# Expert-weight phase: weighted pick matrices moved to the scalar engine, span pipeline re-staggered, row turns redistributed between the two phases of each dense quarter

A Trainium2 kernel in raw Bass, reviewed for correctness before it was run.

## The reference

~~~python
import jax, jax.numpy as jnp
from jax import lax
import numpy as np
D_MODEL = 2048
BATCH = 1
SEQ = 256
DEPTH = 1
DEC_BATCH = 1
DEC_SEQ = 256
PAST_LEN = 128
HEAD_DIM = 128
EPS = 1e-6
QBLOCK = 128
GRID_W = 64
A_GROUPS = ((128, 1), (512, 4), (2048, 16))
A_HEADS_PER_GROUP = 4
A_HEADS = A_HEADS_PER_GROUP * len(A_GROUPS)
A_WIDTH = A_HEADS * HEAD_DIM
A_OUT = A_HEADS_PER_GROUP * HEAD_DIM
ROPE_THETA_A = 500000.0
ROT_A = HEAD_DIM // 4
B_Q_HEADS = 8
B_KV_HEADS = 2
B_Q_WIDTH = B_Q_HEADS * HEAD_DIM
B_KV_WIDTH = B_KV_HEADS * HEAD_DIM
ROPE_THETA_B = 10000.0
AXIAL_HALF = HEAD_DIM // 2
IN_SPLITS = (A_WIDTH, A_WIDTH, A_WIDTH, B_Q_WIDTH, B_KV_WIDTH, B_KV_WIDTH, D_MODEL, D_MODEL)
IN_WIDTH = sum(IN_SPLITS)
PEER_HEADS = 8
PEER_NKEYS = 128
PEER_EXPERTS = PEER_NKEYS * PEER_NKEYS
PEER_QDIM = 256
PEER_TOPK = 16
PEER_CHUNK = 128
kernel_name = "hybrid_dilated_axial_peer_encoder"
def rms_norm(x, g):
    xf = x.astype(jnp.float32)
    y = xf * lax.rsqrt(jnp.mean(xf * xf, axis=-1, keepdims=True) + EPS)
    return (y * g.astype(jnp.float32)).astype(x.dtype)
def rope_cos_sin(pos, dim, theta):
    inv = theta ** (-(jnp.arange(0, dim, 2, dtype=jnp.float32) / dim))
    ang = pos.astype(jnp.float32)[:, None] * inv[None, :]
    return jnp.cos(ang), jnp.sin(ang)
def apply_rope(x, cos, sin):
    xf = x.astype(jnp.float32)
    x1, x2 = jnp.split(xf, 2, axis=-1)
    c = cos[None, :, None, :]
    s = sin[None, :, None, :]
    return jnp.concatenate([x1 * c - x2 * s, x2 * c + x1 * s], axis=-1).astype(x.dtype)
def banded_attention(q, k, v, half):
    n, length, nh, dh = q.shape
    nb = -(-length // QBLOCK)
    lp = nb * QBLOCK
    kw = QBLOCK + 2 * half
    qp = jnp.pad(q, ((0, 0), (0, lp - length), (0, 0), (0, 0)))
    kp = jnp.pad(k, ((0, 0), (half, lp - length + half), (0, 0), (0, 0)))
    vp = jnp.pad(v, ((0, 0), (half, lp - length + half), (0, 0), (0, 0)))
    kidx = jnp.arange(nb)[:, None] * QBLOCK + jnp.arange(kw)[None, :]
    kb = kp[:, kidx]
    vb = vp[:, kidx]
    qb = qp.reshape(n, nb, QBLOCK, nh, dh)
    s = jnp.einsum('nbqhd,nbkhd->nbhqk', qb, kb).astype(jnp.float32) * (dh ** -0.5)
    key_pos = kidx - half
    q_pos = jnp.arange(nb)[:, None] * QBLOCK + jnp.arange(QBLOCK)[None, :]
    rel = key_pos[:, None, :] - q_pos[:, :, None]
    key_ok = (key_pos[:, None, :] >= 0) & (key_pos[:, None, :] < length)
    mask = (jnp.abs(rel) <= half) & (key_ok | (q_pos[:, :, None] >= length))
    s = jnp.where(mask[None, :, None], s, -jnp.inf)
    lse = jax.nn.logsumexp(s, axis=-1)
    p = jnp.exp(s - lse[..., None]).astype(v.dtype)
    o = jnp.einsum('nbhqk,nbkhd->nbqhd', p, vb).reshape(n, lp, nh, dh)[:, :length]
    lse = lse.transpose(0, 1, 3, 2).reshape(n, lp, nh)[:, :length]
    return o, lse
def dilated_group(q, k, v, window, dilation):
    bn, length, nh, dh = q.shape
    ls = length // dilation
    half = (window // 2) // dilation
    def to_res(t):
        return t.reshape(bn, ls, dilation, nh, dh).transpose(0, 2, 1, 3, 4).reshape(bn * dilation, ls, nh, dh)
    o, lse = banded_attention(to_res(q), to_res(k), to_res(v), half)
    o = o.reshape(bn, dilation, ls, nh, dh).transpose(0, 2, 1, 3, 4).reshape(bn, length, nh, dh)
    lse = lse.reshape(bn, dilation, ls, nh).transpose(0, 2, 1, 3).reshape(bn, length, nh)
    return o, lse
def gqa_dense_blocked(q, k, v):
    bn, length, hq, dh = q.shape
    hkv = k.shape[2]
    grp = hq // hkv
    nb = length // QBLOCK
    qb = q.reshape(bn, nb, QBLOCK, hkv, grp, dh).transpose(1, 0, 2, 3, 4, 5)
    scale = dh ** -0.5
    def one_block(qblk):
        s = jnp.einsum('bqkgd,bskd->bkgqs', qblk, k).astype(jnp.float32) * scale
        p = jax.nn.softmax(s, axis=-1).astype(v.dtype)
        return jnp.einsum('bkgqs,bskd->bqkgd', p, v)
    o = lax.map(one_block, qb)
    return o.transpose(1, 0, 2, 3, 4, 5).reshape(bn, length, hq * dh)
def peer(h, w_pq, sub_keys, u_emb, v_emb):
    bn, length, d = h.shape
    t = bn * length
    ht = h.reshape(t, d)
    q = (ht @ w_pq).reshape(t, PEER_HEADS, 2, PEER_QDIM // 2)
    s = jnp.einsum('thcd,hcnd->thcn', q, sub_keys).astype(jnp.float32)
    v1, i1 = lax.top_k(s[:, :, 0], PEER_TOPK)
    v2, i2 = lax.top_k(s[:, :, 1], PEER_TOPK)
    cand = (v1[..., :, None] + v2[..., None, :]).reshape(t, PEER_HEADS, PEER_TOPK * PEER_TOPK)
    cv, ci = lax.top_k(cand, PEER_TOPK)
    e = (jnp.take_along_axis(i1, ci // PEER_TOPK, axis=-1) * PEER_NKEYS
         + jnp.take_along_axis(i2, ci % PEER_TOPK, axis=-1))
    g = jax.nn.softmax(cv, axis=-1)
    nc = t // PEER_CHUNK
    sel = PEER_HEADS * PEER_TOPK
    def chunk(args):
        hc, ec, gc = args
        a = jnp.einsum('ckd,cd->ck', u_emb[ec], hc)
        coef = (jax.nn.gelu(a.astype(jnp.float32), approximate=False) * gc).astype(v_emb.dtype)
        return jnp.einsum('ck,ckd->cd', coef, v_emb[ec])
    out = lax.map(chunk, (ht.reshape(nc, PEER_CHUNK, d), e.reshape(nc, PEER_CHUNK, sel),
                          g.reshape(nc, PEER_CHUNK, sel)))
    return out.reshape(bn, length, d).astype(h.dtype)
def encoder_layer(x, g_mix, w_in, qn_a, kn_a, qn_b, kn_b, w_br_a, w_br_b, w_out,
                  g_ffn, w_pq, sub_keys, u_emb, v_emb):
    bn, length, _ = x.shape
    h = rms_norm(x, g_mix)
    proj = h @ w_in
    cuts = [int(c) for c in np.cumsum(IN_SPLITS)[:-1]]
    qa, ka, va, qb, kb, vb, ga, gb = jnp.split(proj, cuts, axis=-1)
    qa = rms_norm(qa.reshape(bn, length, A_HEADS, HEAD_DIM), qn_a)
    ka = rms_norm(ka.reshape(bn, length, A_HEADS, HEAD_DIM), kn_a)
    va = va.reshape(bn, length, A_HEADS, HEAD_DIM)
    cos_a, sin_a = rope_cos_sin(jnp.arange(length), ROT_A, ROPE_THETA_A)
    qa = jnp.concatenate([apply_rope(qa[..., :ROT_A], cos_a, sin_a), qa[..., ROT_A:]], axis=-1)
    ka = jnp.concatenate([apply_rope(ka[..., :ROT_A], cos_a, sin_a), ka[..., ROT_A:]], axis=-1)
    outs, lses = [], []
    for gi, (window, dilation) in enumerate(A_GROUPS):
        hs = slice(gi * A_HEADS_PER_GROUP, (gi + 1) * A_HEADS_PER_GROUP)
        o_g, l_g = dilated_group(qa[:, :, hs], ka[:, :, hs], va[:, :, hs], window, dilation)
        outs.append(o_g)
        lses.append(l_g)
    wts = jax.nn.softmax(jnp.stack(lses, axis=0), axis=0)
    oa = jnp.sum(wts[..., None].astype(va.dtype) * jnp.stack(outs, axis=0), axis=0)
    oa = oa.reshape(bn, length, A_OUT)
    rows = length // GRID_W
    row_ids = jnp.repeat(jnp.arange(rows), GRID_W)
    col_ids = jnp.tile(jnp.arange(GRID_W), rows)
    cos_r, sin_r = rope_cos_sin(row_ids, AXIAL_HALF, ROPE_THETA_B)
    cos_c, sin_c = rope_cos_sin(col_ids, AXIAL_HALF, ROPE_THETA_B)
    def axial(t):
        return jnp.concatenate([apply_rope(t[..., :AXIAL_HALF], cos_r, sin_r),
                                apply_rope(t[..., AXIAL_HALF:], cos_c, sin_c)], axis=-1)
    qb = axial(rms_norm(qb.reshape(bn, length, B_Q_HEADS, HEAD_DIM), qn_b))
    kb = axial(rms_norm(kb.reshape(bn, length, B_KV_HEADS, HEAD_DIM), kn_b))
    vb = vb.reshape(bn, length, B_KV_HEADS, HEAD_DIM)
    ob = gqa_dense_blocked(qb, kb, vb)
    merged = jax.nn.sigmoid(ga) * (oa @ w_br_a) + jax.nn.sigmoid(gb) * (ob @ w_br_b)
    x = x + merged @ w_out
    x = x + peer(rms_norm(x, g_ffn), w_pq, sub_keys, u_emb, v_emb)
    return x
def setup_inputs(seed: int = 0) -> dict:
    key = jax.random.key(seed)
    ks = jax.random.split(key, 16)
    f32 = jnp.float32
    def nrm(k, shape, scale):
        return jax.random.normal(k, shape, f32) * scale
    def gain(k, shape):
        return 1.0 + 0.02 * jax.random.normal(k, shape, f32)
    return {
        "x_prompt": jax.random.normal(ks[0], (BATCH, SEQ, D_MODEL), f32),
        "x_sample": jax.random.normal(ks[1], (DEC_BATCH, DEC_SEQ, D_MODEL), f32),
        "g_mix": gain(ks[2], (DEPTH, D_MODEL)),
        "w_in": nrm(ks[3], (DEPTH, D_MODEL, IN_WIDTH), D_MODEL ** -0.5),
        "qn_a": gain(ks[4], (DEPTH, HEAD_DIM)),
        "kn_a": gain(ks[5], (DEPTH, HEAD_DIM)),
        "qn_b": gain(ks[6], (DEPTH, HEAD_DIM)),
        "kn_b": gain(ks[7], (DEPTH, HEAD_DIM)),
        "w_br_a": nrm(ks[8], (DEPTH, A_OUT, D_MODEL), A_OUT ** -0.5),
        "w_br_b": nrm(ks[9], (DEPTH, B_Q_WIDTH, D_MODEL), B_Q_WIDTH ** -0.5),
        "w_out": nrm(ks[10], (DEPTH, D_MODEL, D_MODEL), D_MODEL ** -0.5),
        "g_ffn": gain(ks[11], (DEPTH, D_MODEL)),
        "w_pq": nrm(ks[12], (DEPTH, D_MODEL, PEER_HEADS * PEER_QDIM), D_MODEL ** -0.5),
        "sub_keys": nrm(ks[13], (DEPTH, PEER_HEADS, 2, PEER_NKEYS, PEER_QDIM // 2), (PEER_QDIM // 2) ** -0.5),
        "u_emb": nrm(ks[14], (DEPTH, PEER_EXPERTS, D_MODEL), D_MODEL ** -0.5),
        "v_emb": nrm(ks[15], (DEPTH, PEER_EXPERTS, D_MODEL), PEER_HEADS ** -0.5),
    }
def reference(x_prompt, x_sample, g_mix, w_in, qn_a, kn_a, qn_b, kn_b, w_br_a, w_br_b, w_out,
              g_ffn, w_pq, sub_keys, u_emb, v_emb):
    y_prompt = x_prompt
    y_sample = x_sample
    for l in range(DEPTH):
        y_prompt = encoder_layer(y_prompt, g_mix[l], w_in[l], qn_a[l], kn_a[l], qn_b[l], kn_b[l],
                                 w_br_a[l], w_br_b[l], w_out[l], g_ffn[l], w_pq[l], sub_keys[l],
                                 u_emb[l], v_emb[l])
        y_sample = encoder_layer(y_sample, g_mix[l], w_in[l], qn_a[l], kn_a[l], qn_b[l], kn_b[l],
                                 w_br_a[l], w_br_b[l], w_out[l], g_ffn[l], w_pq[l], sub_keys[l],
                                 u_emb[l], v_emb[l])
    return (y_prompt, y_sample)
_drawn_inputs = setup_inputs
def setup_inputs(seed=0):
    import zlib
    import numpy as np
    out = dict(_drawn_inputs(seed))
    spreads = {}
    factors = {'g_mix': 5.079, 'qn_a': 7.549, 'kn_a': 6.558, 'qn_b': 8.0, 'kn_b': 8.0, 'g_ffn': 8.0}
    for name, (base, spread) in spreads.items():
        noise = np.random.default_rng([zlib.crc32(name.encode()), seed]).standard_normal(out[name].shape)
        drawn = base * np.exp(spread * noise) if base else spread * noise
        out[name] = __import__('jax').numpy.asarray(drawn.astype(out[name].dtype))
    for name, factor in factors.items():
        out[name] = (out[name] * factor).astype(out[name].dtype)
    return out
~~~

## The kernel before

This version passed the check below.

Parts that the change does not touch are left out, as marked.

~~~python
import numpy as np
import concourse.bass as bass
from concourse import mybir
F32 = mybir.dt.float32
F32R = mybir.dt.float32r
BF16 = mybir.dt.bfloat16
U32 = mybir.dt.uint32
ALU = mybir.AluOpType
ACT = mybir.ActivationFunctionType
AX = mybir.AxisListType
P = 128
D = 2048
KC = D // P
TOK = 256
NT = TOK // P
REQ = 2
BR_A, BR_SLABS = 2, 6
DH = 128
SCALE = DH ** -0.5
EPS = 1e-6
CT = 512
SK = 2
SPC = KC // SK
RING = 4
ROWS = 4
A_HEADS, A_MERGED, A_GROUPS = 12, 4, 3
B_HEADS, B_KV = 8, 2
QKV_CT = 12
GATE_CT = 8
ROT = 16
PH, NKEYS, TOPK = 8, 128, 16
SEL = PH * TOPK
GROUPS = NT * SEL // 8
QUARTERS, QB = 4, NKEYS // 4
BODY = 8
SPAN = 8
ROUNDS = QB // BODY
NEG = -1.0e30
LOWEST = -3.0e38
TILE_ORDER = (0, 3, 1, 4, 2, 5, 9, 10, 11, 6, 7, 8)
N_QK = 9
QK_PAIRS = 5
QK_OPS = 14
SQUARES = 4 * (QK_PAIRS - 1) + NT
N_UNITS = 16
N_OUT = 12
def out_of(u):
    return u // 2 if u < 8 else u - 4
class Counter:
    def __init__(self, sem):
        self.sem, self.n, self.base = sem, 0, 0
    def after(self, eng, ins):
        self.n += 1
        ins.then_inc(self.sem, 1)
        eng.wait_ge(self.sem, self.base + self.n)
def encoder(nc, x, g_mix_b, g_ffn_b, w_in, gains, w_br_a, w_br_b, w_out, w_pq, sub_keys, u_emb, v_emb,
            ident_c, mask_c, rope_a_c, rope_b_c, iota_c, y):
    base = 16512
    place = {}
    def at(name, offset, shape, dtype):
        place[name] = nc.alloc_sbuf_tensor_at(name, [P] + shape, dtype, offset=offset)
        return place[name]
# ... lines 63 to 84 left out
    R_HT = o; o += 32768
    R_RAW = o; o += 49152
    R_OT = o; o += 24576
    R_W = o; o += 16384
    R_SPLIT = o; o += 19968
    R_H2 = o; o += 16384
    R_ROWS = o; o += 32768
# ... lines 92 to 145 left out
    ps = nc.alloc_psum_tensor("ps", [P, 8, 512], F32)
    S = nc.alloc_semaphore
# ... lines 148 to 200 left out
    with block_cm as block:
        @block.sync
        def _(sp):
# ... lines 204 to 237 left out
            for table, q in order:
                blocks = (u_emb, v_emb)[table].rearrange("(b p) d -> p b d", p=P)
                with sp.Fori(0, ROUNDS) as i:
                    for j in range(2 * BODY):
                        sp.wait_ge(lo_ready, i * (2 * BODY) + (table_g0[table, q] + j - RING + 1))
                        sp.dma_start(w[:, j % RING, :, :].rearrange("p k c -> p (k c)").unsqueeze(1),
                                     blocks[:, bass.ds(i * BODY + (QB * q + j // 2), 1), D // 2 * (j % 2):D // 2 * (j % 2 + 1)]
                                     ).then_inc(w_loaded[j % RING], 16)
        @block.gpsimd
        def _(pool):
            pool.wait_ge(consts_in, 96)
            pool.wait_ge(staged, 1)
            def gather(K, j, table):
                pool.wait_ge(used, K * 8 + (8 * GROUPS * table + j + 2))
                pool.tensor_tensor(tick[:, j // 2:j // 2 + 1], iota[:, 0:1], iota[:, 0:1], ALU.add).then_inc(ticked, 1)
                for jj in (j, j + 1):
                    pool.indirect_dma_start(rows[:, jj % ROWS, :], None, (u_emb, v_emb)[table],
                                            bass.IndirectOffsetOnAxis(ap=stage_i[:, jj:jj + 1], axis=0)).then_inc(row_in[jj % ROWS], 16)
            for table in range(2):
                with pool.Fori(0, GROUPS) as i:
# ... lines 258 to 260 left out
        def _(act):
# ... lines 262 to 264 left out
            def split_hi(g_, j):
                act.wait_ge(w_loaded[j % RING], loads(g_, j))
                act.wait_ge(slab_done, g_ + 1)
                act.activation(w_hi[:, j % 2, :, :], w[:, j % RING, :, :], ACT.Copy).then_inc(hi_ready, 1)
            def loads(g_, j):
                return (g_ - (j % RING)) * (16 // RING) + 16
            def stream(ph, evacuate, beside=lambda i, j: None):
                def pair(i, first=False):
                    for c in range(2):
                        for j in range(SPC):
# ... lines 275 to 279 left out
                def out(ct, side):
                    act.wait_ge(slab_done, ct * SPC + (ph["g0"] + SPC + 2))
                    evacuate(ct, side).then_inc(acc_free, 1)
                pair(0, True)
                if ph is phases[0]["qkv"] or ph is phases[1]["qkv"]:
                    with act.Fori(1, A_GROUPS + 1) as i:
                        pair(i)
                    for i in range(A_GROUPS + 1, QKV_CT // 2):
                        pair(i)
                else:
                    with act.Fori(1, ph["pairs"]) as i:
                        pair(i)
                out(2 * ph["pairs"] - 1, 1)
            act.wait_ge(eps_ready, 1)
            def normalise(k):
                for t in range(NT):
                    if t:
                        act.wait_ge(sum_ready, NT * k + t)
                    act.activation(junk[:, :], (xin if k % 2 == 0 else x1)[:, t, :], ACT.Square,
                                   accum_out=stat[:, t:t + 1]).then_inc(sum_ready, 1)
                act.wait_ge(mean_ready, k + 1)
                act.activation(stat[:, 4:6], stat[:, 2:4], ACT.Sqrt).then_inc(root_ready, 1)
                for t in range(NT):
                    for q in range(4):
                        m = k * 8 + t * 4 + q
                        act.wait_ge(turned, m + 1)
                        act.activation(ht_hi[:, 4 * q:4 * q + 4, t * P:(t + 1) * P],
                                       ps[:, 4 + q, :].rearrange("p (k t) -> p k t", k=4), ACT.Copy).then_inc(turn_hi, 1)
            def second_terms(q, i, b):
                act.wait_ge(picks_free, i * BODY + (TOK // SPAN * q + b + 3))
                act.activation(low[b % 2][:, :, :], ps[:, 6 + b % 2, :].rearrange("p (m a k) -> p a m k", m=SPAN, a=2)[:, 1, :, :],
                               ACT.Copy).then_inc(low_ready, 1)
            def u_blocks(q, b0, count, stored=None):
                g0 = table_g0[0, q] + 2 * b0
                def activate(b, par):
                    act.wait_ge(slab_done, b * 2 + (g0 + 2 + 2))
                    act.activation(coefs[:, q % 2, bass.ds(b + b0, 1), :].rearrange("p a t -> p (a t)"),
                                   ps[:, 4 + par, 0:TOK], ACT.Gelu).then_inc(a_free, 1)
                def blocks(i, first=False):
                    for j in range(2 * BODY):
                        act.wait_ge(u_turned, i * (2 * BODY) + (2 * (QB * q + b0) + j + 1))
                        act.wait_ge(slab_done, i * (2 * BODY) + (g0 + j + 1))
                        act.activation(w_hi[:, j % 2, :, :], ps[:, 2 * (j % 2):2 * (j % 2) + 2, :], ACT.Copy).then_inc(hi_ready, 1)
                        if j % 2 == 0 and not (first and j == 0):
                            if stored and first and j == 2:
                                act.wait_ge(y_half, 16 * stored)
                            activate(i * BODY + (j // 2 - 1), (j // 2 - 1) % 2)
                        if j % 2 and q:
                            second_terms(q - 1, i, j // 2)
                blocks(0, True)
                with act.Fori(1, count // BODY) as i:
                    blocks(i)
                activate(count - 1, 1)
            n = 0
            for r in range(REQ):
                ph = phases[r]
                xr = x[r].rearrange("(t p) d -> p t d", p=P)
                yr = y[r].rearrange("(t p) d -> p t d", p=P)
                enter(act, "act", n)
                act.dma_start(xin[:, :, :], xr).then_inc(x_in, 16)
                act.dma_start(gvec[:, :], g_mix_b).then_inc(g_in, 16)
                act.wait_ge(x_in, 16 * (r + 1))
                normalise(2 * r)
                leave(act, "act"); n += 1
                enter(act, "act", n)
                def squares(i, j):
                    tiles = 2
                    if isinstance(i, int):
                        tiles = (0, 2, 2, 2, 2, 1)[i]
                    if j < 4 or not tiles:
                        return
                    heads = 4 if tiles == 2 else B_KV
                    if j == 4:
                        act.wait_ge(roped, i + QK_PAIRS * r)
                    c, t = (j - 4) // 2, j % 2
                    if c < tiles:
                        for h in range(heads):
                            k = 4 * (j - 4) + h if tiles == 2 else t * heads + h
                            ins = act.activation(sq[:, 4 * (j - 4) + h, :], raw[:, bass.ds(i * 2 + (c - 2), 1), t, h * DH:(h + 1) * DH].rearrange("p a d -> p (a d)"),
                                                 ACT.Square, accum_out=ss[:, k:k + 1])
                        ins.then_inc(squared, 1)
                    if j == 7:
                        n_ = 16 if tiles == 2 else NT * heads
                        act.wait_ge(squared, i * 4 + (SQUARES * r) if tiles == 2 else SQUARES * (r + 1))
                        act.activation(root[:, 0:n_], ss[:, 0:n_], ACT.Sqrt, scale=1.0 / DH, bias=stat[:, 12:13]).then_inc(rooted, 1)
                stream(ph["qkv"], lambda ct, side: act.activation(
                    raw[:, bass.ds(ct, 1), :, :].rearrange("p a t c -> p (a t c)"),
# ... lines 367 to 369 left out
                for u in range(N_QK):
                    act.wait_ge(qk_turned, 9 * r + u + 1)
                    b0 = 4 * (u % 2)
                    if u < 8:
                        act.activation(raw[:, u, :, :], ps[:, b0:b0 + 2, :], ACT.Copy).then_inc(qk_out, 1)
                    else:
                        act.activation(raw[:, u, :, 0:TOK], ps[:, b0, :].rearrange("p (h t) -> p h t", h=2),
                                       ACT.Copy).then_inc(qk_out, 1)
                def exponentials(u):
                    act.wait_ge(sc_max, N_UNITS * r + u + 1)
# ... lines 380 to 389 left out
                def result(u):
                    if u >= 8 or u % 2 == 1:
                        o_ = out_of(u)
                        act.wait_ge(pv_ready, N_OUT * r + o_ + 1)
                        act.activation(ot_hi[:, o_, :], ps[:, 6 + o_ % 2, 0:TOK], ACT.Copy).then_inc(o_hi, 1)
                exponentials(0)
                for u in range(N_UNITS):
# ... lines 397 to 403 left out
                    if u < 8:
                        act.activation(pt[:, o_ % 2, :, t * P:(t + 1) * P],
                                       ps[:, 4:6, :].rearrange("p b c -> p (b c)")[:, 0:768].rearrange("p (k q) -> p k q", k=6),
                                       ACT.Copy).then_inc(pt_ready, 1)
                    else:
                        act.activation(pt[:, o_ % 2, 0:2, :], ps[:, 4, :].rearrange("p (k q) -> p k q", k=2),
                                       ACT.Copy).then_inc(pt_ready, 1)
                    if u:
                        result(u - 1)
# ... lines 413 to 420 left out
                for ct in range(4):
# ... lines 422 to 424 left out
                    act.wait_ge(merged, 4 * r + ct + 1)
                    act.activation(ht_hi[:, 4 * ct:4 * ct + 4, :], m1[:, :, :], ACT.Copy).then_inc(merged_hi, 1)
                leave(act, "act"); n += 1
                enter(act, "act", n)
# ... lines 429 to 438 left out
                for i in range(2 * ph["pq"]["pairs"] * SPC):
                    split_hi(ph["pq"]["g0"] + i, i % RING)
                    if i % SPC == 3 and i > SPC:
# ... lines 442 to 445 left out
                        act.activation(qt[:, 4 * ct:4 * ct + 4, :].rearrange("p a t -> p (a t)"),
                                       ps[:, 2 * (ct % 2):2 * (ct % 2) + 2, :].rearrange("p b c -> p (b c)"),
                                       ACT.Copy).then_inc(acc_free, 1)
                act.wait_ge(slab_done, ph["pq"]["g0"] + SPC * 4 + 2)
                act.activation(qt[:, 12:16, :].rearrange("p a t -> p (a t)"),
                               ps[:, 2:4, :].rearrange("p b c -> p (b c)"), ACT.Copy).then_inc(acc_free, 1)
                for q in range(4):
                    act.wait_ge(sk_turned, 4 * r + q + 1)
                    act.activation(skt[:, 4 * q:4 * q + 4, :].rearrange("p a n -> p (a n)"), ps[:, 4 + q, :],
                                   ACT.Copy).then_inc(sk_out, 1)
                leave(act, "act"); n += 1
                enter(act, "act", n)
                for q in range(8):
                    act.wait_ge(s_ready, 8 * r + q + 1)
                    t, c = q // 4, q % 4
                    act.activation(s[:, t, 4 * c:4 * c + 4, :].rearrange("p a n -> p (a n)"), ps[:, q, :],
                                   ACT.Copy).then_inc(s_out, 1)
                for t in range(NT):
                    if r == 1:
                        u_blocks(0, QB // NT * t, QB // NT)
                    act.wait_ge(shifted, NT * r + t + 1)
                    act.activation(gsel[r][:, t, :], gsel[r][:, t, :], ACT.Exp).then_inc(exped, 1)
                if r == 1:
                    act.wait_ge(sel_turned, 1)
                    act.activation(sel_t[:, 0:2, :].rearrange("p a t -> p (a t)"), ps[:, 6, :], ACT.Copy)
                    act.activation(sel_t[:, 2, :], ps[:, 7, 0:TOK], ACT.Copy)
                leave(act, "act"); n += 1
            yr = [y[r].rearrange("(t p) d -> p t d", p=P) for r in range(REQ)]
            for q in range(QUARTERS):
                enter(act, "act", n)
                if q == 0:
                    act.wait_ge(dots_done, 1)
                    act.activation(coef[:, :, :], dots[:, :, :], ACT.Gelu).then_inc(gelu_done, 1)
                    act.dma_start(acc[:, :, :], yr[0]).then_inc(x1_back, 16)
                if q + 1 < QUARTERS:
                    u_blocks(q + 1, 0, QB, q)
                else:
                    with act.Fori(0, ROUNDS) as i:
                        for b in range(BODY):
                            second_terms(q, i, b)
                leave(act, "act"); n += 1
                enter(act, "act", n)
                g0 = table_g0[1, q]
                def blocks(i):
                    for j in range(2 * BODY):
                        split_hi(i * (2 * BODY) + (g0 + j), j)
                        if j % 2 == 0:
                            act.wait_ge(c_lo_ready, i * BODY + (QB * q + j // 2 + 1))
                            act.activation(c_hi[:, j // 2 % 2, :],
                                           coefs[:, q % 2, bass.ds(i * BODY + j // 2, 1), :].rearrange("p a t -> p (a t)"),
                                           ACT.Copy).then_inc(c_hi_ready, 1)
                with act.Fori(0, ROUNDS - 1) as i:
                    blocks(i)
                act.wait_ge(c_hi_ready, QB * (q + 1) - BODY)
                act.wait_ge(c_lo_ready, QB * (q + 1) - BODY + 2)
                if q:
                    act.wait_ge(y_half, 16 * q)
                act.dma_start(total[q % 2][:, :, :], yr[1]).then_inc(x1_in1, 16)
                blocks(ROUNDS - 1)
                leave(act, "act"); n += 1
                enter(act, "act", n)
                act.wait_ge(total_done, q + 1)
                act.dma_start(yr[1], total[q % 2][:, :, :]).then_inc(y_half, 16)
                leave(act, "act"); n += 1
# ... lines 510 to 514 left out
        def _(dve):
# ... lines 516 to 520 left out
            dve.memset(stat[:, 12:13], EPS).then_inc(eps_ready, 1)
            def split_lo(g_, j):
                dve.wait_ge(hi_ready, g_ + 1)
                dve.tensor_tensor(w_lo[:, j % 2, :, :], w[:, j % RING, :, :], w_hi[:, j % 2, :, :].bitcast(F32),
                                  ALU.subtract).then_inc(lo_ready, 1)
            def turn(K, j, table, t):
                first = table
                n_ = K * 8 + (8 * GROUPS * first + j)
                if j == 0:
                    dve.wait_ge(copied, K + (GROUPS * first + 1))
                    if table:
                        dve.wait_ge(used, n_ + ROWS)
                        dve.tensor_copy(stage_d[:, :], coef[:, :, :].rearrange("p t k -> p (t k)")[:, bass.ds(K * 8, 8)]).then_inc(copied, 1)
                        dve.wait_ge(copied, K + (GROUPS * first + 2))
                row = rows[:, j % ROWS, :]
                dve.wait_ge(row_in[j % ROWS], K * (16 * 8 // ROWS) + (16 * 8 // ROWS * GROUPS * first + 16 * (j // ROWS + 1)))
                if table == 0:
                    dve.tensor_tensor_reduce(out=row, in0=row, in1=h2[0][:, t, :], scale=1.0, scalar=0.0, op0=ALU.mult,
                                             op1=ALU.add, accum_out=stage_d[:, j:j + 1]).then_inc(used, 1)
                else:
                    dve.wait_ge(used, n_ + ROWS)
                    dve.scalar_tensor_tensor(acc[:, t, :], row, stage_d[:, j:j + 1], acc[:, t, :],
                                             ALU.mult, ALU.add).then_inc(used, 1)
                if j in (3, 7):
                    h = j // 4
                    dve.wait_ge(ticked, K * 4 + (4 * GROUPS * first + 2 * h + 2))
                    dve.tensor_copy(stage_i[:, 4 * h:4 * h + 4],
                                    eidx[:, bass.ds(K * 8 + (8 * GROUPS * table + 8 + 4 * h), 4)])
                if j == 7 and table == 0:
                    dve.wait_ge(used, n_ + ROWS + 1)
                    dve.tensor_copy(dots[:, :, :].rearrange("p t k -> p (t k)")[:, bass.ds(K * 8, 8)], stage_d[:, :]).then_inc(copied, 1)
            def split_turned(g_, j):
                dve.wait_ge(hi_ready, g_ + 1)
                dve.tensor_tensor(w_lo[:, j % 2, :, :], ps[:, 2 * (j % 2):2 * (j % 2) + 2, :],
# ... lines 555 to 584 left out
            def normalise(k, src, dst):
                dve.wait_ge(sum_ready, NT * (k + 1))
                dve.tensor_scalar(stat[:, 2:4], stat[:, 0:2], 1.0 / D, EPS, ALU.mult, ALU.add).then_inc(mean_ready, 1)
                dve.wait_ge(mean_ready, k + 1)
                dve.wait_ge(root_ready, k + 1)
                inverse_root(own, stat[:, 2:4], stat[:, 4:6], stat[:, 6:8], stat[:, 8:10])
                for t in range(NT):
                    dve.scalar_tensor_tensor(dst[:, t, :], src[:, t, :], stat[:, 6 + t:7 + t], gvec[:, :],
                                             ALU.mult, ALU.mult).then_inc(normed, 1)
                for t in range(NT):
                    for q in range(4):
# ... lines 596 to 602 left out
            for r in range(REQ):
# ... lines 604 to 635 left out
                def tile_of(i, c):
                    return raw[:, bass.ds(i * 2 + (c - 2), 1), :, :].rearrange("p a t d -> p (a t) d")
                def rotate(first, second, cos, sin, tmp):
                    dve.tensor_tensor(tmp(0), first, cos, ALU.mult)
                    dve.tensor_tensor(tmp(1), second, sin, ALU.mult)
# ... lines 641 to 669 left out
                def maxima(u):
# ... lines 671 to 674 left out
                    if u < 8:
                        own.after(dve, dve.tensor_tensor_reduce(
                            out=prob[:, u % 2, :], in0=ps[:, b0:b0 + 2, :].rearrange("p b c -> p (b c)")[:, 0:768],
                            in1=mask[:, u % 2, :], scale=1.0, scalar=LOWEST, op0=ALU.add, op1=ALU.max, accum_out=ust[:, u, 0:1]))
                        dve.tensor_scalar(ust[:, u, 2:3], ust[:, u, 0:1], -SCALE, None, ALU.mult).then_inc(sc_max, 1)
                    else:
                        own.after(dve, dve.tensor_reduce(ust[:, u, 0:2], ps[:, b0, :].rearrange("p (t k) -> p t k", t=NT), AX.X, ALU.max))
                        dve.tensor_scalar(ust[:, u, 2:4], ust[:, u, 0:2], -SCALE, None, ALU.mult).then_inc(sc_max, 1)
                def rest(u):
                    if u >= 8 or u % 2 == 1:
# ... lines 685 to 690 left out
                for u in range(N_UNITS):
# ... lines 692 to 695 left out
                    if u < 8:
                        own.after(dve, dve.reciprocal(ust[:, u, 6:7], ust[:, u, 4:5]))
                        dve.tensor_scalar(prob[:, u % 2, :], prob[:, u % 2, :], ust[:, u, 6:7], None, ALU.mult).then_inc(p_ready, 1)
                    else:
                        own.after(dve, dve.reciprocal(ust[:, u, 6:8], ust[:, u, 4:6]))
# ... lines 701 to 712 left out
                for ct in range(4):
# ... lines 714 to 717 left out
                    for side in range(2):
# ... lines 719 to 721 left out
                        dve.tensor_tensor((m1, m2)[side][:, :, :].rearrange("p a t -> p (a t)"),
                                          ps[:, 2 * side:2 * side + 2, :].rearrange("p b c -> p (b c)"),
                                          sg[:, KC * side + 4 * ct:KC * side + 4 * ct + 4, :].rearrange("p a t -> p (a t)"),
                                          ALU.mult).then_inc(acc_free, 1)
                    dve.wait_ge(acc_free, 2 + ph["branch"]["a0"] + 2 * ct + 2)
                    dve.tensor_tensor(m1[:, :, :], m1[:, :, :], m2[:, :, :], ALU.add).then_inc(merged, 1)
# ... lines 728 to 752 left out
                for t in range(NT):
# ... lines 754 to 775 left out
                    dve.tensor_tensor(gsel[r][:, t, :].rearrange("p (h k) -> p h k", h=PH), cv[:, :, :],
                                      cv[:, :, 0:1].to_broadcast([P, PH, TOPK]), ALU.subtract).then_inc(shifted, 1)
                    cflat = ci[:, :, :].rearrange("p h k -> p (h k)")
                    pairs_i = topf[:, :, :].rearrange("p (h c) k -> p h c k", c=2)
# ... lines 780 to 804 left out
                    own.after(dve, dve.reciprocal(gsum[:, :], gsum[:, :]))
                    own.after(dve, dve.tensor_tensor(gv, gv, gsum[:, :].unsqueeze(2).to_broadcast([P, PH, TOPK]), ALU.mult))
                if r == 1:
                    dve.drain().then_inc(sel_ready, 1)
                else:
                    dve.tensor_copy(stage_i[:, :], eidx[:, 0:8]).then_inc(staged, 1)
                leave(dve, "dve"); n += 1
            assert taken[0] == NT * SEL
            dve.wait_ge(copied, GROUPS + 1)
            dve.drain().then_inc(dots_done, 1)
            for q in range(QUARTERS):
                enter(dve, "dve", n)
                if q == 0:
                    dve.wait_ge(gelu_done, 1)
                    own.after(dve, dve.tensor_tensor(coef[:, :, :], coef[:, :, :], gsel[0][:, :, :], ALU.mult))
                    own.after(dve, dve.tensor_copy(weight_split[:, 0, :], sel_t[:, 2, :]))
                    own.after(dve, dve.tensor_tensor(weight_split[:, 1, :], sel_t[:, 2, :], weight_split[:, 0, :].bitcast(F32), ALU.subtract))
                    dve.wait_ge(x1_back, 16)
                dense = q + 1 < QUARTERS
                def both_terms(span, c):
                    dve.wait_ge(low_ready, span + (TOK // SPAN * q + 1))
                    term = ps[:, 6 + c, :].rearrange("p (m a k) -> p a m k", m=SPAN, a=2)[:, 0, :, :]
                    dve.tensor_tensor(term, term, low[c][:, :, :], ALU.add).then_inc(summed, 1)
                def weigh(span, c):
                    dve.wait_ge(summed, span + (TOK // SPAN * q + 1))
                    cs = coefs[:, q % 2, :, bass.ds(span * SPAN, SPAN)]
                    weights = ps[:, 6 + c, :].rearrange("p (m a k) -> p a k m", m=SPAN, a=2)[:, 0, :, :]
                    dve.tensor_tensor(cs, cs, weights, ALU.mult).then_inc(weighed, 1)
                def spans(i, first=False):
                    for j in range(BODY):
                        c, span = j % 2, bass.ds(i * (BODY * SPAN) + SPAN * j, SPAN)
                        if dense:
                            split_turned(i * (2 * BODY) + (table_g0[0, q + 1] + 2 * j), 0)
                        dve.wait_ge(picks_free, i * BODY + (TOK // SPAN * q + j + 1))
                        dve.tensor_tensor(match1[:, c, :, :], iota[:, QB * q:QB * (q + 1)].unsqueeze(1).to_broadcast([P, SPAN, QB]),
                                          sel_t[:, 0, span].unsqueeze(2).to_broadcast([P, SPAN, QB]),
                                          ALU.is_equal).then_inc(matched, 1)
                        if not (first and j == 0):
                            both_terms(i * BODY + (j - 1), 1 - c)
                        dve.tensor_tensor(pick2[:, c, :, :], iota[:, :].unsqueeze(1).to_broadcast([P, SPAN, NKEYS]),
                                          sel_t[:, 1, span].unsqueeze(2).to_broadcast([P, SPAN, NKEYS]), ALU.is_equal)
                        dve.wait_ge(matched, i * BODY + (TOK // SPAN * q + j + 1))
                        dve.tensor_tensor(pick1[c][:, :, :, :], match1[:, c, :, :].unsqueeze(1).to_broadcast([P, 2, SPAN, QB]),
                                          weight_split[:, :, span].bitcast(F32).unsqueeze(3).to_broadcast([P, 2, SPAN, QB]),
                                          ALU.mult).then_inc(picks_ready, 1)
                        if not (first and j == 0):
                            weigh(i * BODY + (j - 1), 1 - c)
                        if dense:
                            split_turned(i * (2 * BODY) + (table_g0[0, q + 1] + 2 * j + 1), 1)
                        turn(i + 2 * ROUNDS * q, j, 1, q // 2)
                spans(0, True)
                with dve.Fori(1, ROUNDS) as i:
                    spans(i)
                both_terms(TOK // SPAN - 1, 1)
                weigh(TOK // SPAN - 1, 1)
                leave(dve, "dve"); n += 1
                enter(dve, "dve", n)
                with dve.Fori(0, ROUNDS) as i:
                    for j in range(2 * BODY):
                        split_lo(i * (2 * BODY) + (table_g0[1, q] + j), j)
                        if j % 2 == 0:
                            dve.wait_ge(c_hi_ready, i * BODY + (QB * q + j // 2 + 1))
                            dve.tensor_tensor(c_lo[:, j // 2 % 2, :],
                                              coefs[:, q % 2, bass.ds(i * BODY + j // 2, 1), :].rearrange("p a t -> p (a t)"),
                                              c_hi[:, j // 2 % 2, :].bitcast(F32), ALU.subtract).then_inc(c_lo_ready, 1)
                        else:
                            turn(i + (2 * ROUNDS * q + ROUNDS), j // 2, 1, q // 2)
                leave(dve, "dve"); n += 1
                enter(dve, "dve", n)
                dve.wait_ge(x1_in1, 16 * (q + 1))
                for t in range(NT):
                    for c in range(4):
                        v = total[q % 2][:, t, c * CT:(c + 1) * CT]
                        ins = dve.tensor_tensor(v, ps[:, 4 * t + c, :], v, ALU.add)
                ins.then_inc(total_done, 1)
                leave(dve, "dve"); n += 1
            dve.drain().then_inc(acc_done, 1)
        @block.tensor
        def _(pe):
            pe.wait_ge(consts_in, 96)
            pe.sem_inc(slab_done, 2)
            pe.sem_inc(acc_free, 2)
            for sem in (picks_free, weighed, a_free, c_lo_ready):
                pe.sem_inc(sem, 2)
            def slab(g_, j, ks, form, lhs, b0, first, last):
                hi, lo = lhs
                for part, (wt, other) in enumerate(((w_hi, hi), (w_hi, lo), (w_lo, hi))):
                    if part == 0:
                        pe.wait_ge(hi_ready, g_ + 1)
                    if part == 2:
                        pe.wait_ge(lo_ready, g_ + 1)
                    for kk in range(SK):
                        k = ks + kk
                        start = first and part == 0 and kk == 0
                        stop = last and part == 2 and kk == SK - 1
                        if form == "rows":
                            for t in range(NT):
# ... lines 902 to 928 left out
            def u_blocks(q, between=lambda i, b: None):
                g0 = table_g0[0, q]
                def turn_block(G, j):
                    pe.wait_ge(w_loaded[j % RING], (G + (g0 - j % RING)) * (16 // RING) + 16)
                    pe.wait_ge(lo_ready, G + (g0 - 1))
                    for k in range(8):
                        ins = pe.transpose(ps[:, 2 * (j % 2) + k // 4, k % 4 * P:(k % 4 + 1) * P],
                                           w[:, j % RING, k // 4, k % 4 * P:(k % 4 + 1) * P], ident[:, :])
                    ins.then_inc(u_turned, 1)
                def blocks(i, last=False):
                    for j in range(2 * BODY):
                        if not (last and j == 2 * BODY - 1):
                            turn_block(i * (2 * BODY) + (j + 1), j + 1)
                        c, b = j % 2, j // 2
                        if c == 0:
                            pe.wait_ge(a_free, i * BODY + (QB * q + b + 1))
                        for part, (wt, other) in enumerate(((w_hi, ht_hi), (w_hi, ht_lo), (w_lo, ht_hi))):
                            if part == 0:
                                pe.wait_ge(hi_ready, i * (2 * BODY) + (g0 + j + 1))
                            if part == 2:
                                pe.wait_ge(lo_ready, i * (2 * BODY) + (g0 + j + 1))
                            for k in range(8):
                                ins = pe.matmul(ps[:, 4 + b % 2, 0:TOK], wt[:, j % 2, k // 4, k % 4 * P:(k % 4 + 1) * P],
                                                other[:, 8 * c + k, :], start=(c == 0 and part == 0 and k == 0),
                                                stop=(c == 1 and part == 2 and k == 7))
                        ins.then_inc(slab_done, 1)
                        if c == 0:
                            between(i, b)
                turn_block(0, 0)
                with pe.Fori(0, ROUNDS - 1) as i:
                    blocks(i)
                blocks(ROUNDS - 1, True)
            n = 0
            for r in range(REQ):
                ph = phases[r]
                enter(pe, "pe", n)
                normalise(2 * r, x1)
                leave(pe, "pe"); n += 1
                enter(pe, "pe", n)
                stream(ph["qkv"], "rows")
                leave(pe, "pe"); n += 1
                enter(pe, "pe", n)
                pe.wait_ge(roped, QK_PAIRS * (r + 1) + 1)
                for u in range(N_QK):
                    nh = 4 if u < 8 else 2
                    if u >= 2:
                        pe.wait_ge(qk_out, 9 * r + u - 1)
                    b0 = 4 * (u % 2)
                    for h in range(nh):
                        for t in range(NT):
                            ins = pe.transpose(ps[:, b0 + h // 2, (h % 2) * TOK + t * P:(h % 2) * TOK + (t + 1) * P],
# ... lines 980 to 1074 left out
            for q in range(QUARTERS):
                def products(i, b):
                    c = b % 2
                    pe.wait_ge(picks_ready, i * BODY + (TOK // SPAN * q + b + 1))
                    pe.wait_ge(weighed, i * BODY + (TOK // SPAN * q + b + 1))
                    for m in range(SPAN):
                        ins = pe.matmul(ps[:, 6 + c, 2 * m * QB:2 * (m + 1) * QB], pick2[:, c, m, :], pick1[c][:, :, m, :],
                                        start=True, stop=True)
                    ins.then_inc(picks_free, 1)
                enter(pe, "pe", n)
                if q + 1 < QUARTERS:
# ... lines 1086 to 1095 left out
                with pe.Fori(0, ROUNDS) as i:
                    for j in range(2 * BODY):
                        c, b = j % 2, j // 2
                        for part, (cf, wt) in enumerate(((c_hi, w_hi), (c_lo, w_hi), (c_hi, w_lo))):
                            if part == 0:
                                pe.wait_ge(hi_ready, i * (2 * BODY) + (g0 + j + 1))
                                pe.wait_ge(c_hi_ready, i * BODY + (QB * q + b + 1))
                            if part == 1:
                                pe.wait_ge(c_lo_ready, i * BODY + (QB * q + b + 3))
                            if part == 2:
                                pe.wait_ge(lo_ready, i * (2 * BODY) + (g0 + j + 1))
# ... lines 1107 to 1113 left out
def kernel(**inputs):
# ... lines 1115 to 1139 left out
    args = [nc.dram_tensor(k, v.shape, F32, kind="ExternalInput").ap() for k, v in arrays.items()]
    y = nc.dram_tensor("y", (REQ, TOK, D), F32, kind="ExternalOutput").ap()
# ... lines 1142 to 1145 left out
~~~

## The change

The change relieves the vector engine in the dense expert quarters. The product of match and weight that fills `pick1` moves to the scalar engine, as sixteen Copy activations per span whose per-partition `scale` is a column of `weight_split`. The tensor engine issues `products` after the second half of each block, and the scalar engine takes `second_terms` one block later, so each engine has slack. The gathered-row turns are split unevenly in the dense quarters, by `SPREAD_TURNS` and `V_TURNS`, so that the longer phase of each dense quarter absorbs more of them.

~~~diff
--- before.py
+++ after.py
@@ -34,8 +34,9 @@
 QUARTERS, QB = 4, NKEYS // 4
 BODY = 8
 SPAN = 8
 ROUNDS = QB // BODY
+SPREAD_TURNS, V_TURNS = (48, 48, 48, 32), (16, 16, 16, 32)
 NEG = -1.0e30
 LOWEST = -3.0e38
 TILE_ORDER = (0, 3, 1, 4, 2, 5, 9, 10, 11, 6, 7, 8)
 N_QK = 9
@@ -304,8 +305,18 @@
                         m = k * 8 + t * 4 + q
                         act.wait_ge(turned, m + 1)
                         act.activation(ht_hi[:, 4 * q:4 * q + 4, t * P:(t + 1) * P],
                                        ps[:, 4 + q, :].rearrange("p (k t) -> p k t", k=4), ACT.Copy).then_inc(turn_hi, 1)
+            def picks(q, i, b):
+                c, span = b % 2, i * BODY + (TOK // SPAN * q + b)
+                act.wait_ge(matched, span + 1)
+                act.wait_ge(picks_free, span + 1)
+                for m in range(SPAN):
+                    for a in range(2):
+                        tk = i * (BODY * SPAN) + (SPAN * b + m)
+                        ins = act.activation(pick1[c][:, a, m, :], match1[:, c, m, :], ACT.Copy,
+                                             scale=weight_split[:, a, bass.ds(tk, 1)].bitcast(F32))
+                ins.then_inc(picks_ready, 1)
             def second_terms(q, i, b):
                 act.wait_ge(picks_free, i * BODY + (TOK // SPAN * q + b + 3))
                 act.activation(low[b % 2][:, :, :], ps[:, 6 + b % 2, :].rearrange("p (m a k) -> p a m k", m=SPAN, a=2)[:, 1, :, :],
                                ACT.Copy).then_inc(low_ready, 1)
@@ -323,14 +334,18 @@
                         if j % 2 == 0 and not (first and j == 0):
                             if stored and first and j == 2:
                                 act.wait_ge(y_half, 16 * stored)
                             activate(i * BODY + (j // 2 - 1), (j // 2 - 1) % 2)
+                            if q:
+                                second_terms(q - 1, i, j // 2 - 1)
                         if j % 2 and q:
-                            second_terms(q - 1, i, j // 2)
+                            picks(q - 1, i, j // 2)
                 blocks(0, True)
                 with act.Fori(1, count // BODY) as i:
                     blocks(i)
                 activate(count - 1, 1)
+                if q:
+                    second_terms(q - 1, ROUNDS - 1, BODY - 1)
             n = 0
             for r in range(REQ):
                 ph = phases[r]
                 xr = x[r].rearrange("(t p) d -> p t d", p=P)
@@ -481,8 +496,9 @@
                     u_blocks(q + 1, 0, QB, q)
                 else:
                     with act.Fori(0, ROUNDS) as i:
                         for b in range(BODY):
+                            picks(q, i, b)
                             second_terms(q, i, b)
                 leave(act, "act"); n += 1
                 enter(act, "act", n)
                 g0 = table_g0[1, q]
@@ -829,47 +845,50 @@
                     dve.wait_ge(summed, span + (TOK // SPAN * q + 1))
                     cs = coefs[:, q % 2, :, bass.ds(span * SPAN, SPAN)]
                     weights = ps[:, 6 + c, :].rearrange("p (m a k) -> p a k m", m=SPAN, a=2)[:, 0, :, :]
                     dve.tensor_tensor(cs, cs, weights, ALU.mult).then_inc(weighed, 1)
-                def spans(i, first=False):
-                    for j in range(BODY):
-                        c, span = j % 2, bass.ds(i * (BODY * SPAN) + SPAN * j, SPAN)
-                        if dense:
-                            split_turned(i * (2 * BODY) + (table_g0[0, q + 1] + 2 * j), 0)
-                        dve.wait_ge(picks_free, i * BODY + (TOK // SPAN * q + j + 1))
-                        dve.tensor_tensor(match1[:, c, :, :], iota[:, QB * q:QB * (q + 1)].unsqueeze(1).to_broadcast([P, SPAN, QB]),
-                                          sel_t[:, 0, span].unsqueeze(2).to_broadcast([P, SPAN, QB]),
-                                          ALU.is_equal).then_inc(matched, 1)
-                        if not (first and j == 0):
-                            both_terms(i * BODY + (j - 1), 1 - c)
-                        dve.tensor_tensor(pick2[:, c, :, :], iota[:, :].unsqueeze(1).to_broadcast([P, SPAN, NKEYS]),
-                                          sel_t[:, 1, span].unsqueeze(2).to_broadcast([P, SPAN, NKEYS]), ALU.is_equal)
-                        dve.wait_ge(matched, i * BODY + (TOK // SPAN * q + j + 1))
-                        dve.tensor_tensor(pick1[c][:, :, :, :], match1[:, c, :, :].unsqueeze(1).to_broadcast([P, 2, SPAN, QB]),
-                                          weight_split[:, :, span].bitcast(F32).unsqueeze(3).to_broadcast([P, 2, SPAN, QB]),
-                                          ALU.mult).then_inc(picks_ready, 1)
-                        if not (first and j == 0):
-                            weigh(i * BODY + (j - 1), 1 - c)
-                        if dense:
-                            split_turned(i * (2 * BODY) + (table_g0[0, q + 1] + 2 * j + 1), 1)
-                        turn(i + 2 * ROUNDS * q, j, 1, q // 2)
-                spans(0, True)
-                with dve.Fori(1, ROUNDS) as i:
-                    spans(i)
-                both_terms(TOK // SPAN - 1, 1)
-                weigh(TOK // SPAN - 1, 1)
+                def spans(per, n_turns, K0):
+                    rounds = TOK // SPAN // per
+                    per_turns = n_turns // rounds
+                    with dve.Fori(0, rounds) as i:
+                        k = 0
+                        for j in range(per):
+                            c, span = j % 2, bass.ds(i * (per * SPAN) + SPAN * j, SPAN)
+                            if dense:
+                                split_turned(i * (2 * per) + (table_g0[0, q + 1] + 2 * j), 0)
+                            dve.wait_ge(picks_free, i * per + (TOK // SPAN * q + j + 1))
+                            dve.tensor_tensor(match1[:, c, :, :], iota[:, QB * q:QB * (q + 1)].unsqueeze(1).to_broadcast([P, SPAN, QB]),
+                                              sel_t[:, 0, span].unsqueeze(2).to_broadcast([P, SPAN, QB]), ALU.is_equal)
+                            dve.tensor_tensor(pick2[:, c, :, :], iota[:, :].unsqueeze(1).to_broadcast([P, SPAN, NKEYS]),
+                                              sel_t[:, 1, span].unsqueeze(2).to_broadcast([P, SPAN, NKEYS]),
+                                              ALU.is_equal).then_inc(matched, 1)
+                            if dense:
+                                split_turned(i * (2 * per) + (table_g0[0, q + 1] + 2 * j + 1), 1)
+                            if j:
+                                both_terms(i * per + (j - 1), 1 - c)
+                            while k < (j + 1) * per_turns // per:
+                                turn(i * (per_turns // 8) + (K0 + k // 8), k % 8, 1, q // 2)
+                                if j and k == j * per_turns // per:
+                                    weigh(i * per + (j - 1), 1 - c)
+                                k += 1
+                        both_terms(i * per + (per - 1), 1)
+                        weigh(i * per + (per - 1), 1)
+                K0 = sum(SPREAD_TURNS[:q] + V_TURNS[:q]) // 8
+                spans(2 * BODY if dense else BODY, SPREAD_TURNS[q], K0)
                 leave(dve, "dve"); n += 1
                 enter(dve, "dve", n)
-                with dve.Fori(0, ROUNDS) as i:
-                    for j in range(2 * BODY):
-                        split_lo(i * (2 * BODY) + (table_g0[1, q] + j), j)
+                K0 += SPREAD_TURNS[q] // 8
+                per = QB * 8 // V_TURNS[q]
+                with dve.Fori(0, QB // per) as i:
+                    for j in range(2 * per):
+                        split_lo(i * (2 * per) + (table_g0[1, q] + j), j)
                         if j % 2 == 0:
-                            dve.wait_ge(c_hi_ready, i * BODY + (QB * q + j // 2 + 1))
+                            dve.wait_ge(c_hi_ready, i * per + (QB * q + j // 2 + 1))
                             dve.tensor_tensor(c_lo[:, j // 2 % 2, :],
-                                              coefs[:, q % 2, bass.ds(i * BODY + j // 2, 1), :].rearrange("p a t -> p (a t)"),
+                                              coefs[:, q % 2, bass.ds(i * per + j // 2, 1), :].rearrange("p a t -> p (a t)"),
                                               c_hi[:, j // 2 % 2, :].bitcast(F32), ALU.subtract).then_inc(c_lo_ready, 1)
-                        else:
-                            turn(i + (2 * ROUNDS * q + ROUNDS), j // 2, 1, q // 2)
+                        if (j + 1) % (per // 4) == 0:
+                            turn(i + K0, (j + 1) // (per // 4) - 1, 1, q // 2)
                 leave(dve, "dve"); n += 1
                 enter(dve, "dve", n)
                 dve.wait_ge(x1_in1, 16 * (q + 1))
                 for t in range(NT):
@@ -951,9 +970,9 @@
                                 ins = pe.matmul(ps[:, 4 + b % 2, 0:TOK], wt[:, j % 2, k // 4, k % 4 * P:(k % 4 + 1) * P],
                                                 other[:, 8 * c + k, :], start=(c == 0 and part == 0 and k == 0),
                                                 stop=(c == 1 and part == 2 and k == 7))
                         ins.then_inc(slab_done, 1)
-                        if c == 0:
+                        if c == 1:
                             between(i, b)
                 turn_block(0, 0)
                 with pe.Fori(0, ROUNDS - 1) as i:
                     blocks(i)
~~~

## The check

The check is the build for the chip, then a run in the instruction-level simulator with its race detector on. The run must end, and the outputs must be finite and agree with the reference within bounds. The ways it can end:

A. it passes
B. a data race: two accesses to the same memory (SBUF, PSUM or DRAM) that nothing orders, a PSUM bank conflict among them
C. a semaphore race: a wait that different increments can meet, or an increment or clear that is not ordered with a wait and can change what the wait sees
D. deadlock or hang: instructions wait on each other for ever, whether the build finds the cycle, the simulator stops, or the run times out
E. NaN or inf turns up in an output or on the way
F. wrong values: finite, but they differ from the reference by more than the check allows
G. a read of memory that was never written or still holds another tile's data, or an access out of bounds
H. the build refuses the kernel: no space, an operand or instruction that the hardware rules do not allow, or a check of the builder such as low-precision accumulation
I. the chip stops the program with an error

## The review, before the run

**Dynamic scale operand (least trusted).** `scale=weight_split[:, a, bass.ds(tk, 1)].bitcast(F32)` is a `[P, 1]` fp32 pointer whose address depends on the loop register. The Trainium skill's ScalarE page allows a per-partition pointer scale. Every other scalar pointer in the visible code is static, and `turn` even stages its column through `stage_d`. Dynamic slices of this tensor with `.bitcast(F32)` were already used as tensor operands. No shown rule forbids the new use, but no shown line proves it builds. The largest `tk` is 3*64+63 = 255, in bounds.

**`match1` and `pick2`.** DVE writes both, and `matched` is now incremented on the later one. ACT waits `matched >= span + 1`, then increments `picks_ready` on its sixteenth activation, and PE waits on that. This covers `pick2` transitively. DVE reuses slot `c` after `picks_free >= span + 1`. With the initial 2, that means the products of span-2 are finished, and so ACT's reads of `match1` are too. Safe.

**`pick1`.** ACT waits `picks_free` before overwriting, and PE waits `picks_ready`. Only ACT increments `picks_ready` now. Safe.

**`weight_split`.** DVE writes it in quarter 0 before its first `matched`, and ACT reads it only after that wait. Safe.

**`low` and PSUM banks 6 and 7.** `second_terms(b)` waits for `products(b)`, which waited for `weighed` of b-2, so `low[b % 2]` is free. `both_terms` waits `low_ready` and `weigh` waits `summed`, so ACT and DVE do not meet in one bank. PE meanwhile writes the other bank.

**Counts on ACT.** In a dense quarter `second_terms` runs 7 times in the first body, 8 times in each of three more, and once at the end: 32. `picks` runs 4*8 = 32. At j = 0 of later bodies b is -1, which selects bank 7 and threshold i*8+32q+2, both correct for the preceding span. The final threshold is 32q+34, which is 2 plus all products so far.

**Deadlock, dense quarter.** At half 2b ACT produces `hi_ready`, then waits for matmul 2b-1 and `products(b-1)`. These need `split_turned(2b-1)`, `picks(b-1)` and `weigh(b-3)`, all earlier in DVE and ACT order. At half 2b+1 ACT gives `hi_ready` before `picks(b)`. DVE gives `matched` and `split_turned(2b+1)` before it waits on `low_ready` of b-1. The drain after j = 15 needs `second_terms(15)`, which ACT reaches at half 32. To give `hi_ready`, that half needs only `turn_block(32)`, issued before matmul 31, and matmul 30; `second_terms(15)` then also needs matmul 31 and `products(15)`. No need for `split_turned(32)` arises, so no cycle.

**Deadlock, last quarter.** ACT alternates `picks(b)` and `second_terms(b)`. DVE issues match b+1 before `both_terms(b)`, and PE needs only `weigh(b-2)`. The drain after j = 7 depends only on work already released.

**Turn arithmetic.** With `per` 16 and `per_turns` 24, span j runs turns floor(1.5j) to floor(1.5(j+1))-1. There is always at least one, so `weigh` occurs exactly once for each j > 0. K advances by 3 per trip, giving 6 groups, and the V phase adds 2. The last quarter has 4+4. K0 starts at 8q, so the four quarters cover 32 groups in order, and `q // 2` is the right token tile. In V the trigger `(j + 1) % (per // 4) == 0` gives indices 0..7 for `per` 16 and 8.

**Aliased output staging.** The `y_half` wait still precedes the first `activate`, and the V-phase waits on `c_hi_ready` and `c_lo_ready` keep their totals.

**PE order.** `products` after c == 1 no longer splits the accumulation in bank 4 or 5. It used another bank in any case.

**Numerics.** A 0/1 match times the already split weight gives the same two terms as before. No new unwritten read appears.

Chances: A 60, B 5, C 3, D 6, E 1, F 4, G 2, H 18, I 1.
Forecast: A.

## The result

The version passed the check.

## Which parts matter

Each of these was run through the same check:

- the change without its part at lines 833 to 955 (from `def spans(i, first=False):`) of the kernel before: failed with a data race ("RaceCondition: Single-core race (core 0) / WRITE(pick1_0_54) without proper synchronization with prior op WRITE(pick1_0_54) which is DVE instruction #2357, but this WRITE is only synchronized with DVE instructions through #2355. / Prior Instruction I-15171 : DVE TensorTensor wait:S[matched]>=1 out=[dt.float32r@pick1_0_54_set:[[512, 128], [1, 512]]] in=[dt.bfloat16@match1_121_set:[[512, 128], [0, 2], [1, 256]], dt.float32@weight_split_57_set:[[512, 128], [256, 2], [1, 8], [0, 32]]] op=AluOpType.mult  update:S[picks_ready]++1")

## Why

**Who writes `pick1`.** After the change only `picks` on the scalar engine fills it. The one run with a part left out shows why that matters.

The omitted part, lines 833 to 955, covers the new `spans`, the redistributed turns and the tensor engine's `if c == 1:`. Without it the old DVE multiply into `pick1` stays beside the new activations. The run failed with a data race on `pick1_0_54`. The named prior instruction carries `wait:S[matched]>=1`. The old wait is `i * BODY + (TOK // SPAN * q + j + 1)`, so that is quarter 0, trip 0, span 0.

The other write was ordered only "through #2355", two DVE instructions before #2357. In that span the old code issues match1, pick2, then pick1, so #2355 fits the match1 write that carried `matched`. To the detector, a wait on an increment carried by a DVE compute instruction therefore covers DVE work up to the incrementing instruction and nothing later.

**What `matched` covers now.** `.then_inc(matched, 1)` moved to the `pick2` write, which follows `match1`. `picks` waits `matched >= span + 1`, and its last activation raises `picks_ready`, for which `products` waits. This orders both `match1` and `pick2`.

Had the increment stayed on `match1`, nothing visible would order `pick2` before `products` in the last quarter. In the dense quarters the half-block's `lo_ready` wait would still have covered it. Not run.

**Reuse.** DVE waits `picks_free` at `span + 1` before rewriting `match1[:, c]` and `pick2[:, c]`. With the initial 2, that means the products of two spans back are done, so the activations that fed them are too. The same threshold in `picks` guards `pick1[c]`. `second_terms(b)` follows `products(b)`, which followed `weigh(b-2)`, so `low[b % 2]` and the bank are free.

**Order against deadlock.** In a dense quarter, at odd half 2b+1 ACT gives `hi_ready` and then runs `picks(b)`. PE runs matmul 2b+1 and then `products(b)`. Only at half 2b+2, or after the loop for the last span, does ACT call `second_terms` for span b. Each wait points to work earlier in that chain.

Had `second_terms(b)` stood before `picks(b)` on ACT, it would have waited for `products(b)`. PE holds `products(b)` behind `picks_ready`, which ACT would raise only later. Not run.

**Counts.** In a dense quarter `second_terms` runs 7 + 3*8 + 1 = 32 times. Without the tail call `second_terms(q - 1, ROUNDS - 1, BODY - 1)`, `low_ready` would stop one short and DVE's last `both_terms` would never pass. Not run.

Turns: each DVE trip of 16 spans takes 24 turns, or three groups, so two trips take 48. The second phase adds two trips of 8. The last quarter takes 32 and 32. Every quarter consumes 64, so `K0` starts at 8q and 256 turns cover 32 groups. Since 24/16, and 8/8 in the last quarter, give at least one turn per span, the `weigh` inside the turn loop fires once for each j > 0.

**Numerics.** The match is 0 or 1, so each activation passes on zero or one term of the split weight, as the DVE multiply did.

The pass settles that the register-addressed `scale` builds and runs in the simulator. It does not show which waits are necessary, nor whether the change gained time. Code left out above, such as the last quarter's loop on PE, was not traced.

## On a chip

No chip run is shown. The skill's SBUF page says that a start address held in a register is not checked by the compiler back end; here the scale column moves by whole fp32 elements, so by the code its alignment follows from that of `weight_split`. That the sixteenth activation's increment covers the fifteen before it rests on ScalarE's in-order queue, which the skill's TensorE page states, and on the simulator accepting it.

## The review in hindsight

The forecast was right. The deciding step was following `matched` to the later of the two DVE writes and then through `picks_ready`: "This covers `pick2` transitively." The run with lines 833 to 955 left out supports that reading, because the detector credited the wait with DVE instructions only through #2355, which fits the one that raised the semaphore. "Only ACT increments `picks_ready` now" also named the single-writer condition that the failing variant broke.

The largest doubt, 18 for a build refusal over the dynamic `scale` pointer, was fairly stated as unproven by the lines shown, and the pass closed it. The turn and drain arithmetic was worked with numbers and holds. No real flaw stands out.

## What to carry to other kernels

When a producer moves to another engine, check that the old producer is gone and that the semaphore the new one waits on is raised by the last write it must cover. In the run above, an increment on an earlier instruction of the same engine left a later write unordered. When one buffer of a pair reaches its consumer only through a second engine, follow the chain of increments for both buffers.
